# A change to a kernel

A Trainium2 kernel in raw Bass. Each change is traced through the code before it is run; then its result is given, and at the end why.

## The inputs

From the reference program:

~~~python
D_MODEL = 1024
BATCH = 1
SEQ = 512
DEPTH = 2
DEC_BATCH = 1
DEC_SEQ = 1024
PAST_LEN = 128
EPS = 1e-6
N_EVEN = (DEPTH + 1) // 2
N_ODD = DEPTH // 2
W_A = D_MODEL
S5_GROUP = 16
S5_GROUPS = W_A // S5_GROUP
S5_STATE = 64
MLA_HEADS = D_MODEL // 128
MLA_NOPE = 128
MLA_ROPE = 64
MLA_V = 128
W_B = MLA_HEADS * MLA_V
Q_LORA = (3 * D_MODEL) // 8
KV_LORA = D_MODEL // 4
ROPE_THETA = 10000.0
Q_BLOCK = 128
MLA_SCALE = (MLA_NOPE + MLA_ROPE) ** -0.5
W_C = D_MODEL
MLSTM_HEADS = 4
MLSTM_DH = W_C // MLSTM_HEADS
CONV_WIDTH = 3
CONV_PAD = CONV_WIDTH // 2
W_D = D_MODEL
GLA_HEADS = 4
GLA_DK_TOTAL = W_D // 2
GLA_DK = GLA_DK_TOTAL // GLA_HEADS
GLA_DV = W_D // GLA_HEADS
GATE_RANK = 16
GATE_TAU = 16.0
CHUNK = 64
EVEN_SPLITS = (W_A, W_A, Q_LORA, KV_LORA, MLA_ROPE, W_B)
IN_EVEN = sum(EVEN_SPLITS)
ODD_SPLITS = (W_C, W_C, W_C, W_C, 4 * MLSTM_HEADS, GLA_DK_TOTAL, GLA_DK_TOTAL, W_D, W_D, 2 * GATE_RANK)
IN_ODD = sum(ODD_SPLITS)
F32 = jnp.float32
~~~

The reference program's inputs, by name, type and shape:

~~~text
x_prompt: float32 [1, 512, 1024]
x_sample: float32 [1, 1024, 1024]
pre_norm: float32 [2, 1024]
post_norm: float32 [2, 1024]
e_w_in: float32 [1, 1024, 3776]
e_lam_re: float32 [1, 2, 64, 64]
e_lam_im: float32 [1, 2, 64, 64]
e_log_dt: float32 [1, 2, 64]
e_b_re: float32 [1, 2, 64, 64, 16]
e_b_im: float32 [1, 2, 64, 64, 16]
e_c_re: float32 [1, 2, 64, 16, 64]
e_c_im: float32 [1, 2, 64, 16, 64]
e_d_skip: float32 [1, 1024]
e_w_glu: float32 [1, 1024, 1024]
e_q_norm: float32 [1, 384]
e_w_uq: float32 [1, 384, 1536]
e_kv_norm: float32 [1, 256]
e_w_ukv: float32 [1, 256, 2048]
e_w_out: float32 [1, 2048, 1024]
o_w_in: float32 [1, 1024, 7216]
o_conv_w: float32 [1, 3, 1024]
o_conv_b: float32 [1, 1024]
o_w_q: float32 [1, 4, 256, 256]
o_w_k: float32 [1, 4, 256, 256]
o_gate_b: float32 [1, 16]
o_c_norm: float32 [1, 1024]
o_w_gate2: float32 [1, 2, 16, 512]
o_gate2_b: float32 [1, 2, 512]
o_d_norm: float32 [1, 1024]
o_w_out: float32 [1, 2048, 1024]
~~~

## The kernel

This version passes the check below. Parts that the changes do not touch are left out, as marked.

~~~python
from contextlib import ExitStack
import math
import numpy as np
import concourse.bass as bass
from concourse import mybir
F32 = mybir.dt.float32
F32R = mybir.dt.float32r
ALU = mybir.AluOpType
ACT = mybir.ActivationFunctionType
AX_X = mybir.AxisListType.X
P = 128
D = 1024
KT = D // P
LP, LS = 512, 1024
T = LP + LS
NT = T // P
SEQS = ((0, LP), (LP, LS))
EPS = 1e-6
# ... lines 19 to 23 left out
HEADS, NOPE, VD = 8, 128, 128
MLA_SCALE = (NOPE + ROPE) ** -0.5
G5, GC, ST = 64, 16, 64
CH = 8
NCS, NCP = LS // CH, LP // CH
IN_ODD = 7216
O_U, O_V, O_O, O_Z, O_G, O_Q, O_K, O_VD, O_ZD, O_LR = 0, 1024, 2048, 3072, 4096, 4112, 4624, 5136, 6160, 7184
MH, MD = 4, 256
# ... lines 32 to 37 left out
class Stage:
# ... lines 39 to 56 left out
    def sb(self, name, shape, dt=F32):
        return self.ctx.enter_context(self.nc.sbuf_tensor(f"{self.tag}_{name}", shape, dt))
    def ps(self, name, shape):
        return self.ctx.enter_context(self.nc.psum_tensor(f"{self.tag}_{name}", shape, F32))
    def sem(self, name):
        self.sems.append(self.ctx.enter_context(self.nc.semaphore(f"{self.tag}_{name}")))
        return self.sems[-1]
# ... lines 64 to 70 left out
def by_group(w):
    return w.rearrange("p k (h g c) -> p (k h) c g", g=8, c=GC)
def grouped(w):
    return w.rearrange("p k (h c g) -> p (k h) c g", g=8, c=GC)
# ... lines 75 to 82 left out
            s.sb("ahead", [P, 35 * D + 64])
# ... lines 84 to 87 left out
        self.raw_in = [outer.sem(f"raw_in{u}") for u in range(4)]
        self.first_in = [outer.sem(f"first_in{k}") for k in range(KT)]
        self.ghi_done, self.glo_done, self.whi_done, self.w_ready, self.grp_done = (
            outer.sem(x) for x in ("ghi_done", "glo_done", "whi_done", "w_ready", "grp_done"))
# ... lines 92 to 109 left out
            s.sb("ahead", [P, 35 * D + 64])
# ... lines 111 to 115 left out
def even_front(nc, d, after):
    NPAIR = G5 // 2
    Q = 2 * NPAIR
    TC = CH * GC
    NC = NCS + NCP
# ... lines 121 to 130 left out
    tiles += [("zb", E_ZB + k * P) for k in range(8)] + [("c", E_CQ + k * P) for k in range(5)]
# ... lines 132 to 146 left out
    with Stage(nc, "ef") as s:
        hhi = s.sb("hhi", [P, KT, T], F32R)
        hlo = s.sb("hlo", [P, KT, T], F32R)
        wraw = s.sb("wraw", [P, KT, P])
        wlo = [s.sb(f"wlo{u}", [P, KT, P], F32R) for u in range(2)]
        whi = [s.sb(f"whi{u}", [P, KT, P], F32R) for u in range(2)]
# ... lines 153 to 157 left out
        ss = [s.sb(f"ss{u}", [P, 4]) for u in range(4)]
# ... lines 159 to 164 left out
        raw = [s.sb(f"raw{u}", [P, 4, 2, 2, GC]) for u in range(2)]
# ... lines 166 to 183 left out
        xt = [area[:, u * D:(u + 1) * D] for u in range(4)]
# ... lines 185 to 197 left out
        after.bank = pb
        const_in, s5_in, warm_set, warm_done = (s.sem(x) for x in ("const_in", "s5_in", "warm_set", "warm_done"))
        x_in = [s.sem(f"x_in{u}") for u in range(4)]
        sq_done, ms_done, rt_done, rs_done, xn_done, tp_done, hf_done, hi_done, lo_done = (
            s.sem(x) for x in ("sq_done", "ms_done", "rt_done", "rs_done", "xn_done", "tp_done", "hf_done", "hi_done", "lo_done"))
        w_in = s.sem("w_in")
        whi_done, wlo_done, grp_done, evac_done = (s.sem(x) for x in ("whi_done", "wlo_done", "grp_done", "evac_done"))
        out_done = [s.sem(f"out_done{k}") for k in range(4)]
        chain, sin_in, sin_out, tab_done, z_set = (s.sem(x) for x in ("chain", "sin_in", "sin_out", "tab_done", "z_set"))
        raw_in = [s.sem(f"raw_in{u}") for u in range(2)]
# ... lines 208 to 216 left out
        with s.block() as block:
            @block.sync
            def _(sp):
                def x_load(i):
                    if i >= 4:
                        sp.wait_ge(tp_done, i - 3)
                    src = token_rows(d["x_prompt"] if i < LP // P else d["x_sample"], 0, i)
                    for part, rows_ in src:
                        sp.dma_start(xt[i % 4][part, :], rows_).then_inc(x_in[i % 4], 16)
                def w_load(k):
# ... lines 227 to 229 left out
                    if kind == "kr":
                        parts = [(slice(64 * a, 64 * a + 64), slice(col, col + 64)) for a in range(2)]
                    elif kind == "ks":
                        parts = [(slice(32 * a, 32 * a + 32), slice(col + 32 * (1 - a % 2), col + 32 * (1 - a % 2) + 32)) for a in range(4)]
                    else:
                        parts = [(slice(0, P), slice(col, col + P))]
# ... lines 236 to 256 left out
                def lag_load(b):
# ... lines 258 to 260 left out
                    for t in range(CH):
# ... lines 262 to 269 stand in the diff
                    x_load(i)
                w_load(1)
                for i in range(6, 8):
                    x_load(i)
# ... lines 274 to 307 left out
            def _(pool):
                def w_lo(k):
                    pool.wait_ge(whi_done, k + 1)
                    a, b, c = wlo[k % 2][:, :, :], wraw[:, :, :], whi[k % 2][:, :, :]
                    if tiles[k][0] in ("u", "za"):
                        a, b, c = grouped(a), by_group(b), grouped(c)
                    pool.tensor_tensor(a, b, c.bitcast(F32), ALU.subtract).then_inc(wlo_done, 1)
                def decay(b):
                    if b:
                        pool.wait_ge(scan_done, 2 * b)
                    for dr, at in ((0, (1, NCP, NCP + 1, NC)), (1, (1, NCS, NCS + 1, NC))):
                        for lo, hi in (at[0:2], at[2:4]):
# ... lines 320 to 325 stand in the diff
                    pool.wait_ge(hi_done, i + 1)
# ... lines 327 to 351 left out
            def _(act):
                def w_hi(k):
                    act.wait_ge(w_in, 16 * (k + 1 + {"kr": 1, "ks": 4}.get(tiles[k][0], 0)))
                    if k >= 2:
                        act.wait_ge(grp_done, last_group[k - 2])
                    a, b = whi[k % 2][:, :, :], wraw[:, :, :]
                    if tiles[k][0] in ("u", "za"):
                        a, b = grouped(a), by_group(b)
                    act.activation(a, b, ACT.Copy).then_inc(whi_done, 1)
                def square(i):
                    act.wait_ge(x_in[i % 4], 16 * (i // 4) + 32)
                    if i:
                        act.wait_ge(sq_done, i)
                    act.activation(sq, xt[i % 4], ACT.Square, accum_out=ss[i % 4][:, 0:1]).then_inc(sq_done, 1)
# ... lines 366 to 371 left out
                def store(x):
# ... lines 373 to 387 left out
                    to, first = {"za": (d["za"], 8), "zb": (d["zb"], 16), "c": (d["q2"], 24), "kr": (d["q2"], 24), "ks": (d["q2"], 24)}[kind]
# ... lines 389 to 416 left out
                def lag_copy(b):
# ... lines 418 to 420 left out
                    for to, at in ((slice(0, 7), slice(TC, 2 * TC - GC)), (slice(8, 15), slice(GC, TC))):
                        act.activation(rows[:, :, to, :].rearrange("p j l c -> p j (l c)"),
# ... lines 423 to 436 stand in the diff
                        h_hi(i - 2)
# ... lines 438 to 496 left out
            def _(dve):
# ... lines 498 to 503 left out
                def mean(i):
                    dve.wait_ge(sq_done, i + 1)
                    dve.tensor_scalar(ss[i % 4][:, 1:2], ss[i % 4][:, 0:1], 1.0 / D, EPS, ALU.mult, ALU.add).then_inc(ms_done, 1)
                def scale(i):
# ... lines 508 to 510 left out
                    dve.tensor_scalar(xt[i % 4], xt[i % 4], ss[i % 4][:, 3:4], None, ALU.mult).then_inc(xn_done, 1)
                def gains(i):
                    dve.wait_ge(tp_done, i + 1)
                    if i >= 2:
                        dve.wait_ge(lo_done, i - 1)
                    for h in range(2):
# ... lines 517 to 532 stand in the diff
                dve.wait_ge(s5_in, 80)
                dve.wait_ge(sin_out, 1)
                link(tt(ident2[:, :], ident[0:2 * GC, 0:GC], ident[0:2 * GC, GC:2 * GC], ALU.add))
# ... lines 536 to 865 left out
        w1hi, w1lo = (s.sb(x, [P, KT, W256], F32R) for x in ("whi1", "wlo1"))
        ones = s.sb("ones", [P, P])
        gcol = s.sb("gcol", [P, KC])
        s.sb("gap", [P, 424])
        s.sb("first", [P, 16 * D])
        ghi, glo = (g0hi, start.ghi, g2hi), (g0lo, start.glo, g2lo)
        raw, wraw, whi, wlo = start.raw, (start.wraw, w1raw), (start.whi, w1hi), (start.wlo, w1lo)
        ring = [s.ps(f"ring{k}", [P, 512]) for k in range(4)]
        acc = [s.ps(f"acc{u}", [P, 1024]) for u in range(2)]
        raw_in, ghi_done, glo_done = start.raw_in, start.ghi_done, start.glo_done
        whi_done, w_ready, grp_done, branch = start.whi_done, start.w_ready, start.grp_done, start.branch
        cf_in = [s.sem(f"cf_in{u}") for u in range(2)]
        cf_out = [s.sem(f"cf_out{u}") for u in range(2)]
        one_done, gcol_in, sq_done, ss_mm, ms_done, rt_done, rs_done, cn_done = (
            s.sem(x) for x in ("one_done", "gcol_in", "sq_done", "ss_mm", "ms_done", "rt_done", "rs_done", "cn_done"))
# ... lines 881 to 884 left out
        y_out = [s.sem(f"y_out{k}") for k in range(4)]
# ... lines 886 to 896 left out
                def weights(t):
                    for k in range(KT):
                        sp.dma_start(wraw[t % 2][:, k, :], w[k, :, :, t * W256:(t + 1) * W256]).then_inc(w_in[t % 2], 16)
# ... lines 900 to 968 left out
                def high(i):
                    j, k = divmod(i, KT)
                    c = chunk[j]
                    act.wait_ge(raw_in[i % 4], 16 * (i // 4 + 1))
                    act.activation(ghi[c][:, k, :], raw[i % 4][:, :], ACT.Copy).then_inc(ghi_done, 1)
                def square(i):
                    act.wait_ge(cf_in[i % 2], 16 * (i // 2 + 1))
                    if i:
                        act.wait_ge(ss_mm, 2 * i)
                    act.activation(sq[:, :, :], cf[i % 2][:, :, :], ACT.Square).then_inc(sq_done, 1)
# ... lines 979 to 1013 left out
                def low(i):
                    j, k = divmod(i, KT)
                    c = chunk[j]
                    dve.wait_ge(ghi_done, i + 1)
                    dve.tensor_tensor(glo[c][:, k, :], raw[i % 4][:, :], ghi[c][:, k, :].bitcast(F32), ALU.subtract).then_inc(glo_done, 1)
# ... lines 1019 to 1088 left out
def attention(nc, d, ahead, start):
    KC = 5
    STEPS = 12 * HEADS
# ... lines 1092 to 1131 left out
    made = {x: i + 1 for i, x in enumerate(proj)}
    roped = {x: i for i, x in enumerate([x for x in opening if x[0] == "r"])}
    with Stage(nc, "at") as s:
# ... lines 1135 to 1140 left out
        st = [s.sb(f"st{u}", [P, 4]) for u in range(3)]
# ... lines 1142 to 1144 left out
        s.sb("gap", [P, 40])
        cf, pos, pos_in = start.cf, start.pos, start.pos_in
        with Stage(nc, "ap") as o_:
            o_.sb("latents", [P, 2, KC, 512])
            kr2 = o_.sb("kr2", [P, 2, T])
            rope = o_.sb("rope", [P, 2, LS])
            r1, r2 = ([o_.sb(f"{x}{u}", [P, 512]) for u in range(2)] for x in ("r1", "r2"))
# ... lines 1152 to 1160 stand in the diff
        const_in, third_in, rope_set, over = (s.sem(x) for x in ("const_in", "third_in", "rope_set", "over"))
        kr_in, kr_mul, kr_done, kr_hi, kr_split = (s.sem(x) for x in ("kr_in", "kr_mul", "kr_done", "kr_hi", "kr_split"))
# ... lines 1163 to 1169 left out
        qr_in, qr_hi, qr_done = s.sem("qr_in"), s.sem("qr_hi"), s.sem("qr_done")
        sc_done, mx_done, nm_done, exp_done, rs_done, pr_done, tr_done, hi_done, lo_done, o_done, y_done = (
# ... lines 1172 to 1178 stand in the diff
        wkv = d["e_w_ukv"].rearrange("(k p) n -> p k n", p=P)
# ... lines 1180 to 1197 left out
        with s.block() as block:
            @block.sync
            def _(sp):
# ... lines 1201 to 1262 left out
                for n in range(STEPS + 6):
# ... lines 1264 to 1269 left out
                    if n >= 5 and n % 2 == 1 and (n - 5) // 2 < STEPS // 2:
                        m = (n - 5) // 2
# ... lines 1272 to 1283 stand in the diff
                    pool.wait_ge(hhi_done, h + 1)
                    if h:
                        pool.wait_ge(pj_mm, made["k", h - 1, 0])
# ... lines 1287 to 1322 left out
                for n in range(STEPS):
# ... lines 1324 to 1326 left out
                    if r == 6 and h + 1 < HEADS:
                        head_low(h + 1)
                    if r == 7 and h % 2 == 1 and h + 1 < HEADS:
# ... lines 1330 to 1335 stand in the diff
                    act.wait_ge(start.first_in, 16)
                    act.activation(chi[:, k, cut(chunk[0])], cf[0][:, k, :], ACT.Copy).then_inc(chi_done, 1)
                def latent_high(i):
                    act.wait_ge(third_in if i == 2 else start.second_in, 16)
                    act.activation(chi[:, :, cut(chunk[i])], cf[i % 2][:, :, :], ACT.Copy).then_inc(chi_done, 1)
# ... lines 1341 to 1368 left out
                def scaled(n):
# ... lines 1370 to 1400 left out
                for n in range(STEPS + 2):
# ... lines 1402 to 1412 left out
                    if n < STEPS:
# ... lines 1414 to 1416 left out
                        if r == 5 and h + 1 < HEADS:
# ... lines 1418 to 1425 stand in the diff
                def first_low(x, k):
# ... lines 1427 to 1500 left out
                for n in range(STEPS + 6):
# ... lines 1502 to 1510 left out
                    if 2 <= n < STEPS + 2 and parts(n - 2) == 2:
                        turned_low(n - 2, 1)
                    if n >= 5 and n % 2 == 1 and (n - 5) // 2 < STEPS // 2:
                        gated((n - 5) // 2)
# ... lines 1515 to 1522 stand in the diff
                    i = slot[x]
# ... lines 1524 to 1610 left out
                        mm.then_inc(o_done, 1)
                for x in opening:
# ... lines 1613 to 1618 stand in the diff
                        if 2 <= n < STEPS + 2 and g < parts(n - 2):
                            turn(n - 2, g)
                    if n >= 4 and (n - 4) // 2 < STEPS // 2:
                        values((n - 4) // 2, n % 2)
# ... lines 1623 to 1628 stand in the diff
    def __init__(self, nc, outer, tag, w_out, yt, even):
        self.w = w_out.rearrange("(k p) n -> p k n", p=P)
        self.wg = w_out.rearrange("(k g c) n -> k c g n", g=8, c=GC)
        self.yt = yt.rearrange("(k p) t -> p k t", p=P)
        self.even = even
        self.order = list(range(self.KO)) if even else [(k + KT) % self.KO for k in range(self.KO)]
        with Stage(nc, tag) as s:
            self.whi, self.wlo = ([s.sb(x, [P, D], F32R)] for x in ("whi0", "wlo0"))
            self.yhi = s.sb("yhi", [P, 3, self.KO, P], F32R)
# ... lines 1638 to 1647 stand in the diff
                self.acc = [first, second, third]
        self.bytes = 4 * (2 * D + 2 * 3 * self.KO * P + 3 * D)
        self.raw_in = [outer.sem(f"raw_in{u}") for u in range(3)]
# ... lines 1651 to 1678 stand in the diff
        c, k = slice(h * 512, (h + 1) * 512), self.order[i]
        pe.matmul(self.acc[u][:, c], self.yhi[:, u, k, :], self.whi[i][:, c], start=(i == 0), stop=False)
        pe.matmul(self.acc[u][:, c], self.yhi[:, u, k, :], self.wlo[i][:, c], start=False, stop=False)
        return pe.matmul(self.acc[u][:, c], self.ylo[:, u, k, :], self.whi[i][:, c], start=False, stop=(i == self.KO - 1))
    def begin(self, pe, u, i):
        pe.wait_ge(self.wlo_done, i + 1)
        pe.wait_ge(self.plo_done, i + 1)
        for h in range(2):
            self.product(pe, u, i, h)
# ... lines 1688 to 1691 left out
        self.x_in = [outer.sem(f"x_in{u}") for u in range(4)]
# ... lines 1693 to 1695 left out
         self.lo_done) = (outer.sem(x) for x in ("sq_done", "ms_done", "rt_done", "rs_done", "xn_done", "tp_done", "hf_done",
                                                 "hi_done", "lo_done"))
        self.w_in, self.whi_done, self.wlo_done, self.grp_done = (
            outer.sem(x) for x in ("w_in", "whi_done", "wlo_done", "grp_done"))
        self.w23_in = {k: outer.sem(f"w{k}_in") for k in (2, 3)}
class CellStart:
# ... lines 1702 to 1705 left out
            s.sb("ahead", [P, 21 * D])
            self.whi, self.wlo = (s.sb(x, [P, 2, 512], F32R) for x in ("whi", "wlo"))
            self.wraw = s.sb("wraw", [P, 2, 512])
            self.a = [s.sb(f"a{u}", [P, 2, 512]) for u in range(2)]
            s.sb("gap", [P, 5 * 512])
            self.ahi, self.alo = (s.sb(x, [P, 2, T], F32R) for x in ("ahi", "alo"))
        self.w_in, self.whi_done, self.first_lo, self.ahi_done, self.alo_done, self.grp_done = (
            outer.sem(x) for x in ("w_in", "whi_done", "first_lo", "ahi_done", "alo_done", "grp_done"))
        self.a_in = [outer.sem(f"a_in{u}") for u in range(2)]
    def part(self, g):
# ... lines 1716 to 1718 left out
def out_projection(nc, d, tag, pre, post, segments, even, odd=None):
    KO, NT1, order = pre.KO, pre.NT1, pre.order
    LAST = 4
    segs, first = [], 0
# ... lines 1723 to 1725 left out
    total = first
    with Stage(nc, tag + "w") as s:
        s.sb("ahead", [P, pre.bytes // 4])
        w1raw = s.sb("w1raw", [P, 4, 2, 512])
    with Stage(nc, tag) as s:
        s.sb("ahead", [P, pre.bytes // 4 - 3 * D])
# ... lines 1732 to 1742 stand in the diff
            whr, wlr = (s.sb(x, [P, KO - 4, D], F32R) for x in ("whi", "wlo"))
# ... lines 1744 to 1759 stand in the diff
        x_in = [s.sem(f"x_in{u}") for u in range(2)]
        yhi_done, ylo_done, mm_done, sq_done, ms_done, rt_done, rs_done, n_done, out_ready = (
            s.sem(x) for x in ("yhi_done", "ylo_done", "mm_done", "sq_done", "ms_done", "rt_done", "rs_done", "n_done", "out_ready"))
# ... lines 1763 to 1769 stand in the diff
            odd.first = acc[0][:, 0:512]
# ... lines 1771 to 1774 left out
        def tokens(x, m):
            if even:
                return token_rows(x, 0, m)
            i = m if m < LP // P else m - LP // P
            return [(slice(0, P), x[i * P:(i + 1) * P, :])]
        def loads(m):
# ... lines 1781 to 1786 stand in the diff
                def tile(m):
                    for b in range(2):
                        j = half(m, b)
                        if j - 3 < KO:
                            sp.wait_ge(wlo_done, j - 2)
                        else:
                            sp.wait_ge(ylo_done, j - 2 - KO)
                        sp.dma_start(raw[j % 3][:, :].rearrange("p (k t) -> p k t", k=KO // 2),
                                     yt[:, order[b * KT]:order[b * KT] + KT, m * P:(m + 1) * P]).then_inc(raw_in[j % 3], 16)
                def residual(m):
                    x, _, _ = segs[m]
                    if m >= 2:
                        sp.wait_ge(out_done[m % 2], loads(m - 2))
# ... lines 1800 to 1808 stand in the diff
                tile(NT1)
                sp.wait_ge(plo_done, KO)
# ... lines 1811 to 1863 left out
            def _(act):
                def square(i):
                    act.wait_ge(odd.x_in[i % 4], 16 * (i // 4 + 1))
                    if i:
                        act.wait_ge(odd.sq_done, i)
                    act.activation(tmp[:, :], hx[i % 2][:, :], ACT.Square, accum_out=hss[i % 2][:, 0:1]).then_inc(odd.sq_done, 1)
                    act.wait_ge(odd.ms_done, i + 1)
                    act.activation(hss[i % 2][:, 2:3], hss[i % 2][:, 1:2], ACT.Sqrt).then_inc(odd.rt_done, 1)
# ... lines 1872 to 1875 left out
                def w_hi(k):
                    if k == 0:
                        act.wait_ge(odd.w_in, 16)
                        act.wait_ge(ylo_done, 2 * (total - NT1))
                    else:
                        act.wait_ge(w1_in, 32)
                        act.wait_ge(half_done, 1)
# ... lines 1883 to 1890 stand in the diff
                    act.activation(tmp[:, :], acc[m % 3][:, :], ACT.Square, accum_out=ss[u][:, 0:1]).then_inc(sq_done, 1)
                    act.wait_ge(ms_done, m + 1)
                    act.activation(ss[u][:, 2:3], ss[u][:, 1:2], ACT.Sqrt).then_inc(rt_done, 1)
                    act.wait_ge(out_ready, m + 1)
                    for part, to in tokens(out, m):
                        act.dma_start(to, xt[u][part, :]).then_inc(out_done[u], 16)
# ... lines 1897 to 1899 left out
                    if odd and m == total - 3:
# ... lines 1901 to 1903 left out
                        square(2)
                    if odd and m == total - 2:
                        square(3)
                        h_hi(2)
# ... lines 1908 to 1914 stand in the diff
                    st = hss[i % 2]
                    dve.wait_ge(odd.sq_done, i + 1)
                    dve.tensor_scalar(st[:, 1:2], st[:, 0:1], 1.0 / D, EPS, ALU.mult, ALU.add).then_inc(odd.ms_done, 1)
                    dve.wait_ge(odd.rt_done, i + 1)
                    dve.reciprocal(st[:, 3:4], st[:, 2:3]).then_inc(odd.rs_done, 1)
                    dve.wait_ge(odd.rs_done, i + 1)
                    dve.tensor_scalar(hx[i % 2][:, :], hx[i % 2][:, :], st[:, 3:4], None, ALU.mult).then_inc(odd.xn_done, 1)
                def gains(i):
# ... lines 1923 to 1925 left out
                    for h in range(2):
                        dve.tensor_tensor(hx[i % 2][:, h * 512:(h + 1) * 512].rearrange("p (k t) -> p k t", k=4),
                                          acc[0][:, h * 512:(h + 1) * 512].rearrange("p (k t) -> p k t", k=4),
                                          bc(hgcol[:, 4 * h:4 * h + 4], 2, P), ALU.mult).then_inc(odd.hf_done, 1)
                def w_lo(k):
                    dve.wait_ge(odd.whi_done, k + 1)
# ... lines 1932 to 1941 stand in the diff
                    dve.reciprocal(st[:, 3:4], st[:, 2:3]).then_inc(rs_done, 1)
                    dve.wait_ge(rs_done, m + 1)
                    dve.scalar_tensor_tensor(tmp[:, :], acc[m % 3][:, :], st[:, 3:4], gain[:, :], ALU.mult,
                                             ALU.mult).then_inc(n_done, 1)
                    dve.wait_ge(n_done, m + 1)
                    dve.wait_ge(x_in[u], loads(m))
# ... lines 1948 to 1962 left out
            def _(pe):
# ... lines 1964 to 1973 left out
                def first_group():
# ... lines 1975 to 1977 left out
                    for f in range(KT):
                        ah, al = hwhi[0][:, f, :], hwlo[0][:, f, :]
                        pe.matmul(out, ah, hhi[:, :, f, :], start=(f == 0), stop=False)
# ... lines 1981 to 1993 stand in the diff
                    for k in range(KO - LAST, KO):
                        if u == 0:
                            pe.wait_ge(wlo_done, k + 1)
# ... lines 1997 to 2000 left out
                for m in range(NT1, total):
                    pe.wait_ge(n_done, m - 2)
                    for h in range(2):
                        for k in range(KO):
                            if h == 0 and k % (KO // 2) == 0:
                                pe.wait_ge(ylo_done, 2 * (m - NT1) + k // (KO // 2) + 1)
# ... lines 2007 to 2013 stand in the diff
                    first_group()
def even_out_projection(nc, d, ahead, odd):
    out_projection(nc, d, "eo", ahead, d["post_norm"][0],
                   ((d["x_prompt"], d["x1"][0:LP, :], 0, LP // P), (d["x_sample"], d["x1"][LP:T, :], LP // P, LS // P)), True, odd)
def odd_front(nc, d, start, cell):
# ... lines 2019 to 2021 left out
    rest = [(x, k) for x in ("u", "vc", "o", "z") for k in range(8)]
# ... lines 2023 to 2072 left out
        s.sb("ahead", [P, 28 * D + 512])
# ... lines 2074 to 2081 left out
        wraw = s.sb("wraw", [P, KT, P])
# ... lines 2083 to 2090 left out
        s.sb("gap", [P, 32])
# ... lines 2092 to 2094 left out
        sb_ = s.sb("sb", [P, NT, GV])
# ... lines 2096 to 2102 left out
        gcol, gain = (small[:, 72 + 8 * a:80 + 8 * a] for a in range(2))
        ss = [small[:, 88 + 4 * u:92 + 4 * u] for u in range(4)]
        b2 = [small[:, 104 + 2 * u:106 + 2 * u] for u in range(2)]
        st = [small[:, 108 + 4 * u:112 + 4 * u] for u in range(2)]
        hhi, hlo = (start.h0[0], h1hi, h2hi), (start.h0[1], h1lo, h2lo)
        (w0hi, w1hi), (w0lo, w1lo) = start.w01
        stage, ahead = start.stage, start.raw23
        w2hi, w2lo, w3hi, w3lo = (w23[:, a, :, :] for a in range(4))
        whi, wlo = (w0hi, w1hi, w2hi, w3hi), (w0lo, w1lo, w2lo, w3lo)
# ... lines 2112 to 2124 left out
        xt = [area[:, u * D:(u + 1) * D] for u in range(4)]
# ... lines 2126 to 2135 left out
        const_in, mask_in = s.sem("const_in"), s.sem("mask_in")
        x_in, sq_done, ms_done, rt_done, rs_done = start.x_in, start.sq_done, start.ms_done, start.rt_done, start.rs_done
        xn_done, tp_done, hf_done, hi_done, lo_done = start.xn_done, start.tp_done, start.hf_done, start.hi_done, start.lo_done
        w_in, whi_done, wlo_done, grp_done = start.w_in, start.whi_done, start.wlo_done, start.grp_done
        t_mm, evac_done = s.sem("t_mm"), s.sem("evac_done")
        out_done = [s.sem(f"out_done{k}") for k in range(4)]
# ... lines 2142 to 2149 left out
        y_out = [s.sem(f"y_out{u}") for u in range(2)]
# ... lines 2151 to 2160 left out
                def x_load(i):
                    if i == NT0:
                        for u in range(2):
                            sp.wait_ge(start.x1_done[u], start.x1_total[u])
                    if i >= NT0 + 4:
                        sp.wait_ge(tp_done, i - 3)
                    sp.dma_start(xt[i % 4], d["x1"][i * P:(i + 1) * P, :]).then_inc(x_in[i % 4], 16)
# ... lines 2168 to 2298 left out
                def w_lo(k):
                    pool.wait_ge(whi_done, k + 1)
                    pool.tensor_tensor(wlo[buf(k)], raw_of(k), whi[buf(k)].bitcast(F32), ALU.subtract).then_inc(wlo_done, 1)
# ... lines 2302 to 2323 left out
                def w_hi(k):
                    if k in ahead:
                        act.wait_ge(start.w23_in[k], 16)
                    else:
                        act.wait_ge(w_in, 16 * (k - 2))
                    if k >= 4:
                        act.wait_ge(grp_done, last_group[before(k)])
                    act.activation(whi[buf(k)], raw_of(k), ACT.Copy).then_inc(whi_done, 1)
                def square(i):
                    act.wait_ge(x_in[i % 4], 16 * (i // 4 + 1))
                    if i:
                        act.wait_ge(sq_done, i)
                    act.activation(sq, xt[i % 4], ACT.Square, accum_out=ss[i % 4][:, 0:1]).then_inc(sq_done, 1)
# ... lines 2337 to 2514 left out
                def mean(i):
                    dve.wait_ge(sq_done, i + 1)
                    dve.tensor_scalar(ss[i % 4][:, 1:2], ss[i % 4][:, 0:1], 1.0 / D, EPS, ALU.mult, ALU.add).then_inc(ms_done, 1)
# ... lines 2518 to 2597 left out
                def w_lo(k):
                    dve.wait_ge(whi_done, k + 1)
                    tt(wlo[k], raw_of(k), whi[k].bitcast(F32), ALU.subtract).then_inc(wlo_done, 1)
# ... lines 2601 to 2903 left out
        s.sb("gap", [P, P])
# ... lines 2905 to 2910 left out
        st = small[:, 576:624].rearrange("p (a n) -> p a n", a=4)
        gain, den = small[:, 624:632], [small[:, 632 + 6 * u:638 + 6 * u] for u in range(2)]
# ... lines 2913 to 2915 left out
        a, wraw, whi, wlo, ahi, alo = start.a, start.wraw, start.whi, start.wlo, start.ahi, start.alo
# ... lines 2917 to 2922 left out
        const_in, one_done, wlo_done = s.sem("const_in"), s.sem("one_done"), s.sem("wlo_done")
        w_in, whi_done, first_lo, ahi_done, alo_done, grp_done, a_in = (
            start.w_in, start.whi_done, start.first_lo, start.ahi_done, start.alo_done, start.grp_done, start.a_in)
# ... lines 2926 to 2929 left out
        y_out = ahead.y_out
# ... lines 2931 to 2935 left out
        sq_done, ms_done, rt_done, rs_done, y_done, t_mm, oz_done, yt_done = (
            s.sem(x) for x in ("sq_done", "ms_done", "rt_done", "rs_done", "y_done", "t_mm", "oz_done", "yt_done"))
# ... lines 2938 to 3074 left out
                def high(h):
                    act.wait_ge(w_in, 32 * (h + 1))
                    act.wait_ge(grp_done, 12 * h)
                    act.activation(whi[:, :, :], wraw[:, :, :], ACT.Copy).then_inc(whi_done, 1)
                    for i, c in enumerate(chunk):
                        n, t = 3 * h + i, slice(c * 512, (c + 1) * 512)
                        act.wait_ge(a_in[n % 2], 16 * (n // 2 + 1))
                        act.activation(ahi[:, :, t], a[n % 2][:, :, :], ACT.Copy).then_inc(ahi_done, 1)
# ... lines 3083 to 3103 left out
                def square(g):
                    n = number(*blocks[g % NH])
                    act.wait_ge(hf_done, 2 * (g + 1))
                    if g:
                        act.wait_ge(sq_done, g)
                    act.activation(sq[:, :], hh[:, n, :], ACT.Square, accum_out=st[:, 0, n:n + 1]).then_inc(sq_done, 1)
# ... lines 3110 to 3164 left out
                def low(h, g):
                    i, qk, m = g // 4, g % 4 // 2, g % 2
                    t = slice(chunk[i] * 512, (chunk[i] + 1) * 512)
                    dve.wait_ge(eh_done, 12 * h + g + 1)
                    if h and g == 0:
                        dve.wait_ge(s_mm, done_s[h - 1, 1, SEGS[1][1] - 1, 0])
                    src = bank(h, g)
                    if qk:
                        dve.scalar_tensor_tensor(kl[:, m, t], src, MD ** -0.5, kh[:, m, t].bitcast(F32), ALU.mult, ALU.subtract).then_inc(el_done, 1)
                    else:
                        dve.tensor_tensor(ql[:, m, t], src, qh[:, m, t].bitcast(F32), ALU.subtract).then_inc(el_done, 1)
# ... lines 3176 to 3366 left out
    ahead = FirstPass(nc, sems["ex"], "ew", d["e_w_out"], d["yt"], True)
# ... lines 3368 to 3375 left out
    ahead = FirstPass(nc, sems["oy"], "ow", d["o_w_out"], d["yt"], False)
# ... lines 3377 to 3380 left out
    last, ahead = d["linked"]
# ... lines 3382 to 3469 left out
~~~

## The check

Each version is built for the chip and then run in the instruction-level simulator with its race detector on. The run must end, and the outputs must be finite and agree with the reference within bounds. A version can fail by a data race, a semaphore race, a deadlock, NaN or inf, wrong values, a read of memory that it has not written, or a refusal by the build. The simulator fills memory that was never written with NaN and refuses most reads of bytes that still belong to an earlier tile. The race detector takes semaphore waits and drains, with what follows from them, as order. Queue order serves between TensorE's matmuls and transposes, except in the row-tile case below; on another engine it does not order a compute instruction's write after an earlier compute instruction's read, whatever the distance. It also counts as data races, when nothing orders them, two engines on one PSUM bank and 32-partition quadrant, reads included; two matmuls from different row tiles of one tiling mode into one bank and quadrant; and two Pool instructions in which different Q7 cores both read or both write the same 16 partitions, the cores being counted from each operand's start partition. A wait on an engine's compute instruction covers its earlier compute instructions. Most reads of SBUF or PSUM bytes last written under another tensor's name are refused, padding included.

## Change 1, to the kernel above

~~~diff
--- before.py
+++ after.py
@@ -262,8 +262,8 @@
                         at = (CH - 1 - t) * GC
                         sp.dma_start(wt[t * GC:(t + 1) * GC, :, :],
                                      d["lagrow"][4 * b:4 * b + 4, :, at:at + TC].rearrange("g c n -> c g n")).then_inc(wt_in, 16)
+                x_load(0)
                 w_load(0)
-                x_load(0)
                 sp.dma_start(ident[:, :], d["ident"][:, :]).then_inc(const_in, 16)
                 sp.dma_start(gcol[:, :], d["pre_col"][0]).then_inc(const_in, 16)
                 for i in range(1, 6):
@@ -320,6 +320,7 @@
                             pool.tensor_copy(rho[:, dr, :, lo:hi], bc(keep[:, dr * NPAIR + 2 * b:dr * NPAIR + 2 * b + 2], 2, hi - lo)
                                              ).then_inc(rho_done, 1)
                 pool.memset(warm[:, :], 1.0).then_inc(warm_set, 1)
+                w_lo(0)
                 for i in range(NT):
                     if i == 5:
                         w_lo(1)
@@ -423,14 +424,12 @@
                                        pk[0:2 * GC, :].rearrange("p (j n) -> p j n", j=2)[:, :, at], ACT.Copy).then_inc(row_copy, 1)
                 act.wait_ge(warm_set, 1)
                 act.activation(warm[:, 1:2], warm[:, 0:1], ACT.Sqrt).then_inc(warm_done, 1)
-                w_hi(0)
-                act.wait_ge(const_in, 32)
-                square(0)
                 for i in range(NT + 2):
-                    if i + 1 < NT:
-                        square(i + 1)
                     if i < NT:
+                        square(i)
                         root(i)
+                    if i == 0:
+                        w_hi(0)
                     if i == 6:
                         w_hi(1)
                     if i >= 2:
@@ -517,16 +516,13 @@
                         dve.tensor_tensor(hf[i % 2][:, h * 512:(h + 1) * 512].rearrange("p (k t) -> p k t", k=4),
                                           tp[i % 2][:, h * 512:(h + 1) * 512].rearrange("p (k t) -> p k t", k=4),
                                           bc(gcol[:, 4 * h:4 * h + 4], 2, P), ALU.mult).then_inc(hf_done, 1)
-                dve.wait_ge(whi_done, 1)
-                tt(grouped(wlo[0][:, :, :]), by_group(wraw[:, :, :]), grouped(whi[0][:, :, :]).bitcast(F32), ALU.subtract).then_inc(wlo_done, 1)
-                dve.wait_ge(const_in, 32)
-                mean(0)
                 for i in range(NT + 1):
-                    if i + 1 < NT:
-                        mean(i + 1)
                     if i < NT:
+                        mean(i)
                         scale(i)
                     if i >= 1:
+                        if i == 1:
+                            dve.wait_ge(const_in, 32)
                         gains(i - 1)
                 def sm(k):
                     return keep[:, :] if k == 15 else small[:, k, :]
@@ -1152,9 +1148,10 @@
             rraw = [o_.sb(f"rraw{u}", [P, 2, 3, P]) for u in range(2)]
             rhi, rlo = ([o_.sb(f"{x}{u}", [P, 2, 3, P], F32R) for u in range(2)] for x in ("rhi", "rlo"))
         qrr = s.sb("qrr", [P, T])
-        zb, y = ([s.sb(f"{x}{u}", [P, 256]) for u in range(3)] for x in ("zb", "y"))
         pr = [s.sb(f"pr{u}", [P, LS]) for u in range(3)]
         pth, ptl = ([s.sb(f"{x}{u}", [P, LS // P, 2, P], F32R) for u in range(2)] for x in ("pth", "ptl"))
+        s.sb("second", [P, 5 * LS // 2 - 64])
+        zb, y = ([s.sb(f"{x}{u}", [P, 256]) for u in range(3)] for x in ("zb", "y"))
         sc = [s.ps(f"sc{u}", [P, LS]) for u in range(2)]
         ring = [s.ps(f"ring{u}", [P, 512]) for u in range(3)]
         o = s.ps("o", [P, 512])
@@ -1172,7 +1169,7 @@
             s.sem(x) for x in ("sc_done", "mx_done", "nm_done", "exp_done", "rs_done", "pr_done", "tr_done", "hi_done",
                                "lo_done", "o_done", "y_done"))
         z_in = [s.sem(f"z_in{u}") for u in range(3)]
-        y_out = [s.sem(f"y_out{u}") for u in range(3)]
+        y_out = ahead.y_out
         wn = d["w_uq_nope"].rearrange("(k p) n -> p k n", p=P)
         wr = d["w_uq_rope"].rearrange("(k p) n -> p k n", p=P)
         wsw = d["w_uq_swap"].rearrange("(k p) n -> p k n", p=P)
@@ -1272,12 +1269,12 @@
                         y_store(m)
                         if m + 3 < STEPS // 2:
                             z_load(m + 3)
-                    if n == STEPS - 6:
+                    if n == STEPS - 8:
                         sp.wait_ge(pj_mm, len(made))
-                        for i in range(2):
+                        sp.wait_ge(qr_hi, 2 * HEADS)
+                        sp.wait_ge(qr_done, 2 * HEADS)
+                        for i in range(ahead.loaded):
                             ahead.load(sp, i)
-                for u in range(3):
-                    sp.wait_ge(y_out[u], 16 * STEPS // 6)
             @block.gpsimd
             def _(pool):
                 def head_low(h):
@@ -1330,6 +1327,8 @@
                         value_low((h + 1) // 2)
                     if r == 8 and h + 1 < HEADS:
                         query_split(h + 1, True)
+                for i in range(ahead.made):
+                    ahead.low(pool, i)
             @block.scalar
             def _(act):
                 def first_high(x, k):
@@ -1418,8 +1417,8 @@
                             head_high(h + 1)
                         if r == 6 and h % 2 == 1 and h + 1 < HEADS:
                             value_high((h + 1) // 2)
-                    if n == STEPS - 2:
-                        ahead.high(act, 0)
+                    if n in (STEPS - 6, STEPS - 5):
+                        ahead.high(act, n - STEPS + 6)
             @block.vector
             def _(dve):
                 tt = dve.tensor_tensor
@@ -1515,8 +1514,6 @@
                     if n < STEPS:
                         for x in fillers(n):
                             project_low(x)
-                    if n == STEPS - 2:
-                        ahead.low(dve, 0)
             @block.tensor
             def _(pe):
                 def free(x):
@@ -1613,6 +1610,12 @@
                     (rope_group if x[0] == "r" else project)(x)
                 pe.wait_ge(const_in, 16)
                 for n in range(STEPS + 6):
+                    if n in (STEPS, STEPS + 1):
+                        pe.wait_ge(exp_done, n - 1)
+                        ahead.begin(pe, n - STEPS, 0)
+                    if n in (STEPS + 2, STEPS + 3):
+                        pe.wait_ge(exp_done, STEPS)
+                        ahead.begin(pe, n - STEPS - 2, 1)
                     for g in range(2):
                         if n < STEPS and g < parts(n):
                             scores(n, g)
@@ -1623,6 +1626,7 @@
                     if n < STEPS:
                         for x in fillers(n):
                             project(x)
+                ahead.begin(pe, 2, 0)
 class FirstPass:
     NT1 = 3
     KO = 2 * D // P
@@ -1638,10 +1642,18 @@
             self.ylo = s.sb("ylo", [P, 3, self.KO, P], F32R)
             self.raw = [s.sb(f"raw{u}", [P, D]) for u in range(2)]
             self.xt = [s.sb("xt0", [P, D])]
-            if not even:
+            if even:
+                s.sb("gap", [P, 18 * D + 64])
+                self.third = s.sb("third", [P, 3 * D // 2])
+                s.sb("rest", [P, 31 * D - 18 * D - 64 - 3 * D // 2])
+            else:
                 s.sb("gap", [P, 4 * D])
-                self.whi.append(s.sb("whi1", [P, D], F32R))
-                self.wlo.append(s.sb("wlo1", [P, D], F32R))
+            self.whi.append(s.sb("whi1", [P, D], F32R))
+            self.wlo.append(s.sb("wlo1", [P, D], F32R))
+            if even:
+                self.acc = [s.ps(f"acc{u}", [P, D]) for u in range(3)]
+                self.tmp = s.ps("tmp", [P, D])
+            else:
                 self.raw.append(s.sb("raw2", [P, D]))
                 self.xt.append(s.sb("xt1", [P, D]))
                 third, self.tmp, first, second = (s.ps(x, [P, D]) for x in ("acc2", "tmp", "acc0", "acc1"))
@@ -1651,28 +1663,32 @@
         self.p_in = [outer.sem(f"p_in{u}") for u in range(4)]
         self.whi_done, self.wlo_done, self.phi_done, self.plo_done = (
             outer.sem(x) for x in ("whi_done", "wlo_done", "phi_done", "plo_done"))
-        self.loaded, self.made = (2, 1) if even else (5, 2)
-        if not even:
-            self.y_out = [outer.sem(f"y_out{u}") for u in range(4)]
+        self.loaded, self.made = 3 if even else 5, 2
+        self.y_out = [outer.sem(f"y_out{u}") for u in range(3 if even else 4)]
+        self.y_total = 16 * (HEADS * NT // 2 if even else MH * NT) // len(self.y_out)
+    def weights(self, i):
+        return self.third[:, 0:D] if self.even and i == 2 else self.raw[i % 3][:, :]
     def piece(self, i):
+        if self.even and i == 2:
+            return self.third[:, D:D + self.NT1 * P].rearrange("p (u t) -> p u t", u=self.NT1)
         return self.xt[i // 2 % 2][:, i % 2 * 512:i % 2 * 512 + self.NT1 * P].rearrange("p (u t) -> p u t", u=self.NT1)
     def load(self, sp, i):
         k = self.order[i]
         if i >= 3:
             sp.wait_ge(self.wlo_done, i - 2)
-        sp.dma_start(self.raw[i % 3][:, :], self.wg[k] if self.even and k < KT else self.w[:, k, :]).then_inc(self.raw_in[i % 3], 16)
+        sp.dma_start(self.weights(i), self.wg[k] if self.even and k < KT else self.w[:, k, :]).then_inc(self.raw_in[i % 3], 16)
         if i >= 4:
             sp.wait_ge(self.plo_done, i - 3)
         sp.dma_start(self.piece(i), self.yt[:, k, 0:self.NT1 * P].rearrange("p (u t) -> p u t", u=self.NT1)).then_inc(self.p_in[i % 4], 16)
     def high(self, act, i):
         act.wait_ge(self.raw_in[i % 3], 16 * (i // 3 + 1))
-        act.activation(self.whi[i][:, :], self.raw[i % 3][:, :], ACT.Copy).then_inc(self.whi_done, 1)
+        act.activation(self.whi[i][:, :], self.weights(i), ACT.Copy).then_inc(self.whi_done, 1)
         act.wait_ge(self.p_in[i % 4], 16 * (i // 4 + 1))
         act.activation(self.yhi[:, :, self.order[i], :], self.piece(i), ACT.Copy).then_inc(self.phi_done, 1)
     def low(self, dve, i):
         k = self.order[i]
         dve.wait_ge(self.whi_done, i + 1)
-        dve.tensor_tensor(self.wlo[i][:, :], self.raw[i % 3][:, :], self.whi[i][:, :].bitcast(F32), ALU.subtract).then_inc(self.wlo_done, 1)
+        dve.tensor_tensor(self.wlo[i][:, :], self.weights(i), self.whi[i][:, :].bitcast(F32), ALU.subtract).then_inc(self.wlo_done, 1)
         dve.wait_ge(self.phi_done, i + 1)
         dve.tensor_tensor(self.ylo[:, :, k, :], self.piece(i), self.yhi[:, :, k, :].bitcast(F32), ALU.subtract).then_inc(self.plo_done, 1)
     def product(self, pe, u, i, h):
@@ -1732,11 +1748,14 @@
         w0 = [s.sb(f"w0{x}", [P, KT, P], F32R) for x in ("hi", "lo")]
         s.sb("residual", [P, D])
         if even:
-            whr, wlr = (s.sb(x, [P, KO - 1, D], F32R) for x in ("whi", "wlo"))
-            pre.whi += [whr[:, k, :] for k in range(KO - 1)]
-            pre.wlo += [wlr[:, k, :] for k in range(KO - 1)]
+            whr = s.sb("whi", [P, KO - 2, D], F32R)
+            gain = s.sb("gain", [P, D])
+            wlr = s.sb("wlo", [P, KO - 2, D], F32R)
+            pre.xt.append(s.sb("xt1", [P, D]))
+            pre.whi += [whr[:, k, :] for k in range(KO - 2)]
+            pre.wlo += [wlr[:, k, :] for k in range(KO - 2)]
             pre.raw.append(s.sb("raw2", [P, D]))
-            pre.xt.append(s.sb("xt1", [P, D]))
+            s.sb("second", [P, 2 * D])
         else:
             lastw = s.sb("lastw", [P, 4, D], F32R)
             s.sb("first", [P, 4 * D])
@@ -1744,16 +1763,16 @@
             pre.whi += [whr[:, k, :] for k in range(KO - 4)] + [lastw[:, 0, :], lastw[:, 1, :]]
             pre.wlo += [wlr[:, k, :] for k in range(KO - 4)] + [lastw[:, 2, :], lastw[:, 3, :]]
         whi, wlo, raw, yhi, ylo, xt = pre.whi, pre.wlo, pre.raw, pre.yhi, pre.ylo, pre.xt
-        gain = s.sb("gain", [P, D])
+        if not even:
+            gain = s.sb("gain", [P, D])
         if odd:
             hx = [s.sb("hx", [P, D]), raw[2]]
             hident = s.sb("hident", [P, P])
             hgcol = s.sb("hgcol", [P, KT])
             hss = [s.sb(f"hss{u}", [P, 4]) for u in range(2)]
         ss = [s.sb(f"ss{u}", [P, 4]) for u in range(2)]
-        if even:
-            pre.acc = [s.ps(f"acc{u}", [P, D]) for u in range(3)]
-            pre.tmp = s.ps("tmp", [P, D])
+        parts = s.sb("parts", [P, 4])
+        half_done = s.sem("half_done")
         acc, tmp = pre.acc, pre.tmp
         const_in = s.sem("const_in")
         raw_in, wlo_done, plo_done = pre.raw_in, pre.wlo_done, pre.plo_done
@@ -1763,7 +1782,7 @@
         out_done = odd.x1_done if odd else [s.sem(f"out_done{u}") for u in range(2)]
         yt = d["yt"].rearrange("(k p) t -> p k t", p=P)
         if odd:
-            hc_in, half_done, w1_in = s.sem("hc_in"), s.sem("half_done"), s.sem("w1_in")
+            hc_in, w1_in = s.sem("hc_in"), s.sem("w1_in")
             hhi, hlo = (x[:, 0:2, :, :].rearrange("p u (a k) t -> p (u a) k t", a=2) for x in (yhi, ylo))
             hraw = [raw[1][:, :].rearrange("p (k n) -> p k n", k=KT), w1raw[:, 2:4, 0, :].rearrange("p a (k n) -> p a k n", n=P)]
             hwhi, hwlo = ([w0[u][:, :, :], whr[:, 2 * u:2 * u + 2, 0:512].rearrange("p a (k n) -> p a k n", n=P)] for u in range(2))
@@ -1781,6 +1800,7 @@
             return 16 * sum(len(tokens(d["x1"], k)) for k in range(m % 2, m + 1, 2))
         def half(m, b):
             return KO + 2 * (m - NT1) + b
+        last, sides = total - 1, (slice(0, 512), slice(512, 1024))
         with s.block() as block:
             @block.sync
             def _(sp):
@@ -1800,9 +1820,9 @@
                     for part, src in tokens(x, m):
                         sp.dma_start(xt[m % 2][part, :], src).then_inc(x_in[m % 2], 16)
                 for i in range(pre.loaded, KO):
-                    if not even and i == KT:
-                        for u in range(4):
-                            sp.wait_ge(pre.y_out[u], 16 * NT * MH // 4)
+                    if i == KT:
+                        for x in pre.y_out:
+                            sp.wait_ge(x, pre.y_total)
                     pre.load(sp, i)
                     if i == 5:
                         sp.dma_start(gain[:, :], post.partition_broadcast(P)).then_inc(const_in, 16)
@@ -1883,8 +1903,26 @@
                     act.activation(hwhi[k], hraw[k], ACT.Copy).then_inc(odd.whi_done, 1)
                 for i in range(pre.made, KO):
                     pre.high(act, i)
+                def last_tile():
+                    u = last % 2
+                    act.wait_ge(out_ready, last)
+                    for b, c in enumerate(sides):
+                        if b == 0:
+                            act.wait_ge(half_done, 1)
+                        else:
+                            act.wait_ge(mm_done, total)
+                        act.activation(tmp[:, c], acc[last % 3][:, c], ACT.Square, accum_out=parts[:, b:b + 1]).then_inc(sq_done, 1)
+                    act.wait_ge(ms_done, total + 1)
+                    act.activation(ss[u][:, 2:3], ss[u][:, 1:2], ACT.Sqrt).then_inc(rt_done, 1)
+                    for b, c in enumerate(sides):
+                        act.wait_ge(out_ready, total + b)
+                        for part, to in tokens(segs[last][1], last):
+                            act.dma_start(to[:, c], xt[u][part, c]).then_inc(out_done[u], 16)
                 for x, out, m in segs:
                     u = m % 2
+                    if not odd and m == last:
+                        last_tile()
+                        continue
                     act.wait_ge(mm_done, m + 1)
                     if m:
                         act.wait_ge(out_ready, m)
@@ -1908,7 +1946,7 @@
                         h_hi(3)
                         w_hi(1)
                 for u in range(0 if odd else 2):
-                    act.wait_ge(out_done[u], loads(total - 2 + u))
+                    act.wait_ge(out_done[u], loads(total - 2 + u) + (16 if u == last % 2 else 0))
             @block.vector
             def _(dve):
                 def scale(i):
@@ -1932,10 +1970,31 @@
                     dve.tensor_tensor(hwlo[k], hraw[k], hwhi[k].bitcast(F32), ALU.subtract).then_inc(odd.wlo_done, 1)
                 for i in range(pre.made, KO):
                     pre.low(dve, i)
+                def last_tile():
+                    u = last % 2
+                    st, scaled = ss[u], raw[0]
+                    dve.wait_ge(sq_done, total)
+                    dve.tensor_scalar(parts[:, 2:3], parts[:, 0:1], 1.0 / D, EPS, ALU.mult, ALU.add).then_inc(ms_done, 1)
+                    dve.wait_ge(ylo_done, 2 * (total - NT1))
+                    dve.tensor_tensor(scaled[:, 0:512], acc[last % 3][:, 0:512], gain[:, 0:512], ALU.mult).then_inc(n_done, 1)
+                    dve.wait_ge(sq_done, total + 1)
+                    dve.wait_ge(ms_done, total)
+                    dve.scalar_tensor_tensor(st[:, 1:2], parts[:, 1:2], 1.0 / D, parts[:, 2:3], ALU.mult, ALU.add).then_inc(ms_done, 1)
+                    dve.tensor_tensor(scaled[:, 512:1024], acc[last % 3][:, 512:1024], gain[:, 512:1024], ALU.mult).then_inc(n_done, 1)
+                    dve.wait_ge(rt_done, total)
+                    dve.reciprocal(st[:, 3:4], st[:, 2:3]).then_inc(rs_done, 1)
+                    dve.wait_ge(rs_done, total)
+                    dve.wait_ge(n_done, total + 1)
+                    dve.wait_ge(x_in[u], loads(last))
+                    for c in sides:
+                        dve.scalar_tensor_tensor(xt[u][:, c], scaled[:, c], st[:, 3:4], xt[u][:, c], ALU.mult, ALU.add).then_inc(out_ready, 1)
                 dve.wait_ge(const_in, 16)
                 for x, out, m in segs:
                     u = m % 2
                     st = ss[u]
+                    if not odd and m == last:
+                        last_tile()
+                        continue
                     dve.wait_ge(sq_done, m + 1)
                     dve.tensor_scalar(st[:, 1:2], st[:, 0:1], 1.0 / D, EPS, ALU.mult, ALU.add).then_inc(ms_done, 1)
                     dve.wait_ge(rt_done, m + 1)
@@ -1981,13 +2040,12 @@
                         pe.matmul(out, ah, hlo[:, :, f, :], start=False, stop=False)
                         mm = pe.matmul(out, al, hhi[:, :, f, :], start=False, stop=(f == KT - 1))
                     mm.then_inc(odd.grp_done, 1)
-                if not even:
-                    for k in range(pre.made):
-                        pre.begin(pe, 2, k)
+                for k in range(1 if even else 0, pre.made):
+                    pre.begin(pe, 2, k)
                 for k in range(KO - LAST):
                     pe.wait_ge(wlo_done, k + 1)
                     pe.wait_ge(plo_done, k + 1)
-                    for u in range(NT1 if even or k >= pre.made else 0):
+                    for u in range(NT1 if k >= pre.made else 0):
                         for h in range(2):
                             pre.product(pe, u, k, h)
                 for u in range(NT1):
@@ -2007,7 +2065,7 @@
                             if odd and (m, h, k) in flip_at:
                                 flip(flip_at[m, h, k])
                             mm = pre.product(pe, m % 3, k, h)
-                        if odd and m == total - 1 and h == 0:
+                        if m == last and h == 0:
                             mm.then_inc(half_done, 1)
                     mm.then_inc(mm_done, 1)
                 if odd:
~~~

### Trace

1. Hunks in order.
- even_front: SP swaps `x_load(0)` and `w_load(0)`. `w_lo(0)` moves from DVE to Pool. ACT and DVE lose their one-tile lead, and DVE's `const_in` wait moves to before `gains(0)`.
- attention: `zb`, `y` go behind a pad `second`; `y_out` becomes `ahead.y_out`; the loads move to STEPS-8 with `qr_hi`, `qr_done` waits; the closing `y_out` waits go. `ahead.low` moves to Pool, `ahead.high` to n=90 and 91, and PE gains `ahead.begin`.
- FirstPass: `third`, `whi1`, `wlo1`, the PSUM tensors, `weights`, `y_total`.
- out_projection: new layout, `parts`, `half_done`, `last_tile`, and the first groups.

2. Can even_front lock? ACT trip 0 runs `square(0)` then `root(0)`; DVE trip 0 runs `mean(0)` (sq_done 1) and `scale(0)`. ACT then runs `w_hi(0)`, and Pool's `w_lo(0)` waits whi_done 1. DVE does not wait on Pool before that, and ACT waits only for `warm_set` 1, which Pool's memset gives ahead of `w_lo(0)`. On trip 6, ACT's `w_hi(1)` needs the load behind x tile 5, hence tp_done 2, which is long met. On trip 2, `h_hi(0)` needs `gains(0)`, done in DVE trip 1. The last trips, 12 and 13, only drain. No cycle is visible.

3. Does the lost `const_in` wait bare a read? `gcol` is read in `gains`, after the new wait, and DVE reads `ident` after its loop. PE's transposes also read `ident`; their waits are in lines left out, so nothing is concluded there.

4. Where does `third` lie? Before it stand 2D+6D+6D+2D+D = 17D words, then 18D+64, so it starts at 35D+64. It ends at 36D+576, and `rest` ends at 48D. Thus `whi1` is 48D..49D and `wlo1` 49D..50D.

5. Which attention tensors are there? The stage base is hidden. With qrr at 35D+64, qrr is 1536 words, exactly `third`. Then pr 3072, pth/ptl 8192 and `second` 2496 end at exactly 50D. The pad covers `whi1` and `wlo1`. `zb`, `y` end at 51.5D words = 210944 bytes. The limit is about 208 KiB (224-16) by the Trainium skill's SBUF page, so it fits. SP waits `qr_hi`, `qr_done` and all `pj_mm` before loading. The increment lines of the qr counters are left out.

6. Does the moved `zb` hit live rope data? The ap tensors need 5120+3072+2048+2048+1536+3072 = 16896 words from that base. `zb`, `y` sit at 15296..16832, over the end of rhi1 and over rlo. PE finished the rope groups in `opening`, so the late `y` writes are ordered through PE. The first z loads stand in omitted SP lines, which print no gate. That is a remaining risk, not a shown fault. pr has moved down over the latents; its exp follows scores, which follow the opening that consumed them.

7. PSUM during early `begin`. The tensors start as acc0 banks 0-1, acc1 2-3, acc2 4-5, tmp 6-7; attention has sc0, sc1, ring0..2, o in the same order. At n=96, `exp_done >= 95` covers step 94 on sc0. At n=97, `>= 96` covers step 95 on sc1. At n=98 and 99 product 1 is added to both without start. `begin(pe, 2, 0)` follows the loop: it writes ring0 and ring1. Their last readers split the transposes into pth/ptl, and the last `values`, of m=46 and m=47, consume those outputs, so the reads finish first. Bank 7 is untouched. Each start clears one whole 2 KiB bank, as the PSUM page says, and each half of acc is one bank.

8. Does each product occur once? For u 0 and 1, i 0 and 1 occur in attention. For u 2, i=0 is there and `range(1 if even else 0, pre.made)` gives i=1. The later loop skips k<2. That is complete.

9. Can the handoff lock? SP loads at n=88, after all projections. ACT reaches n=90 and needs those DMAs. SP has already issued z loads to m=44 and y stores to m=41, and `gated(44)` needs only y store 41, so the other engines can run past the projections while SP waits. Pool's low writes are legal SBUF operands. wlo_done 2 is reached for PE.

10. Out-projection addresses: ahead 14D, w0 2D and residual D reach 17D; whr 17..31D; gain 31..32D; wlr 32..46D; xt1 46..47D; raw2 47..48D; second to 50D. Then hx to 51D = 208896 bytes, hident 512, hgcol 32, four statistics tensors at up to 32 each and parts 32: 209600 bytes, below about 212,800. Both lists hold 2+14 = 16 entries.

11. `third` overlaps wlo[5] (35..36D) and wlo[6] (36..37D). Before low(5), load(5) waited wlo_done 3, which is the read of weights(2). Before low(6), load(6) waited wlo_done 4, which covers the piece(2) read, plo 3. ACT's reads precede those through whi_done and phi_done. The write after read is ordered by semaphores.

12. Do stores still in flight at attention's end get overwritten? y lies at 50D+768..51.5D, under hx, hident and statistics. SP waits 16*48//3 = 256 on each of three semaphores at i=8, matching the old 16*96//6. Statistics follow full groups and so follow that wait. The hident load is in an omitted part. Pieces 0..7 read only yt rows of the first branch, so no attention store is needed earlier.

13. `last_tile`: total 12, last 11, u 1. ACT waits out_ready 11, which frees tmp. half_done 1 gives bank 0 of acc[2] and sq_done 12; mm_done 12 gives sq_done 13. DVE makes ms_done 12, waits ylo_done 18 before overwriting raw[0], and reads bank 0 after ACT's square. Then sq_done 13, ms_done 12 to 13, and n_done 12 then 13. ACT's Sqrt waits 13 and gives rt_done 12; rs_done 12 and n_done 13 precede the two final writes, out_ready 12 and 13. The math is (a+b)/D+EPS. Two stores add 32, and the final wait adds 16. One PSUM input per DVE instruction is respected.

14. In that tile PE's h=1 writes and the h=0 readers are in different banks, so the same-bank collision that the PSUM page warns of does not arise.

15. Weighing: the riskiest shown access is the load of `third` over qrr, closed by `sp.wait_ge(qr_done, 2 * HEADS)` with `qr_hi`, followed by the reuse under wlo[5], closed by load(5)'s `self.wlo_done` wait. The hidden z-load gate and the PE wait for ident are left open, with no printed fault. The forecast is a pass.

Verdict before the run: it passes the check (chance of passing: 69 in 100).

### Result

The version passed the check.

## Why change 1 passed

A near version failed with a data race:

~~~text
RaceCondition: Single-core race (core 0)
WRITE(ew_third) without proper synchronization with prior op READ(at_qrr) which is Pool instruction #185, but this WRITE is only synchronized with Pool instructions through #184. The current op is SDMA packets on HWDGE queue of SP (qSPDynamicHW) engines 0,1,2,3,4,5,6,7,8,9,10,11,12,13,14,15 (#552 on engine 0).
Prior Instruction I-9213 :  PL TensorCopy wait:S[at_sc_done]>=84 out=[dt.float32r@at_qr_set:[[1536, 128], [1, 512]]] in=[dt.float32@at_qrr_set:[[1536, 128], [1, 512]]]  update:S[at_qr_hi]++1
[cut]
~~~

From that version to this one:

~~~diff
--- before.py
+++ after.py
@@ -1272,4 +1272,6 @@
                     if n == STEPS - 8:
                         sp.wait_ge(pj_mm, len(made))
+                        sp.wait_ge(qr_hi, 2 * HEADS)
+                        sp.wait_ge(qr_done, 2 * HEADS)
                         for i in range(ahead.loaded):
                             ahead.load(sp, i)
~~~

The riskiest place is the early load of the third weight row. `self.third` lies behind `s.sb("gap", [P, 18 * D + 64])`, on bytes that `qrr` still holds in the attention stage, so the DMA from `ahead.load(sp, 2)` overwrites them.

`sp.wait_ge(pj_mm, len(made))` shows that the projection matmuls are finished. It does not cover Pool's copy out of `qrr`. The near version had only that wait. Its race detector named WRITE(`ew_third`) against READ(`at_qrr`) by Pool instruction #185, a TensorCopy that updates `at_qr_hi`; SP's write was ordered only through #184.

The passing version adds `sp.wait_ge(qr_hi, 2 * HEADS)`, a wait for 16 on the very semaphore that this copy increments, and `sp.wait_ge(qr_done, 2 * HEADS)` before the loads. The rule is the checker's: semaphore waits and drains, with what follows from them, count as order, and a Pool instruction's completion must follow from them before SP's DMA overwrites its source.

Which engine updates `qr_done` is not printed, so which access that second wait alone protects is not shown. Later, `wlo[5]` and `wlo[6]` reuse the bytes of `third`; `load(5)` and `load(6)` wait for `wlo_done` 3 and 4, after the reads of `weights(2)` and `piece(2)`.

On a chip. No chip run of this version is shown, and a pass in the simulator leaves that open.

The trace in hindsight. The forecast was right. Step 5 decided it: it placed `third` exactly over `qrr` and named both waits, and the near run confirms that overlap. Its base was assumed, since the preceding attention tensors are left out.

As printed, after the loop Pool has only the two calls of `ahead.low(pool, i)`, which step 9 names as its low writes.

Steps 3, 5, 6 and 12 rested partly on left-out lines: the PE wait for `ident`, the `qr` increments, the z-load gate and the `hident` load. The pass settles these for the simulator.

To carry over. When a prefetch is placed on bytes that an earlier stage still uses, list every reader of those bytes on every engine and check that each reader's completion follows, for the issuing queue, from a wait or an explicit drain; here the matmul count did not cover Pool's copy.
